# A change to a kernel

A Trainium2 kernel in Tile. Each change is traced through the code before it is run; then its result is given, and at the end why.

## The inputs

From the reference program:

~~~python
D_MODEL = 2048
BATCH = 1
SEQ = 256
DEPTH = 2
DIFF_HEADS = 8
DIFF_HEAD_DIM = 64
DIFF_WIDTH = DIFF_HEADS * 2 * DIFF_HEAD_DIM
PARTIAL_ROPE_DIM = DIFF_HEAD_DIM // 4
MLA_HEADS = 8
MLA_Q_RANK = 512
MLA_KV_RANK = 256
MLA_NOPE_DIM = 128
MLA_ROPE_DIM = 64
MLA_V_DIM = 128
MLA_WIDTH = MLA_HEADS * MLA_V_DIM
IN_SIZES = (DIFF_WIDTH, DIFF_WIDTH, DIFF_WIDTH, MLA_Q_RANK, MLA_KV_RANK, MLA_ROPE_DIM, D_MODEL, D_MODEL)
IN_COLS = 3 * DIFF_WIDTH + MLA_Q_RANK + MLA_KV_RANK + MLA_ROPE_DIM + 2 * D_MODEL
D_FF = -((-8 * D_MODEL) // (3 * 256)) * 256
PLE_DIM = 256
ROPE_THETA = 500000.0
Q_BLOCK = 128
NORM_EPS = 1e-6
SUBLN_EPS = 1e-5
kernel_name = 'hybrid_diffattn_mla_gated_encoder'
_drawn_inputs = setup_inputs
def setup_inputs(seed: int = 0) -> dict:
    key = jax.random.key(seed)
    ks = iter(jax.random.split(key, 32))
    f32 = jnp.float32
    def w(shape, fan_in):
        return jax.random.normal(next(ks), shape, f32) * (fan_in ** -0.5)
    def gain(shape):
        return 1.0 + 0.02 * jax.random.normal(next(ks), shape, f32)
    x = jax.random.normal(next(ks), (BATCH, SEQ, D_MODEL), f32)
    p = jax.random.normal(next(ks), (DEPTH, BATCH, SEQ, PLE_DIM), f32)
    offsets = jax.random.randint(next(ks), (BATCH, 1), 0, SEQ, dtype=jnp.int32)
    positions = jnp.arange(SEQ, dtype=jnp.int32)[None, :] + offsets
    return {
        'x': x,
        'p': p,
        'positions': positions,
        'g_mix': gain((DEPTH, D_MODEL)),
        'w_in': w((DEPTH, D_MODEL, IN_COLS), D_MODEL),
        'lambda_q1': 0.1 * jax.random.normal(next(ks), (DEPTH, DIFF_HEAD_DIM), f32),
        'lambda_k1': 0.1 * jax.random.normal(next(ks), (DEPTH, DIFF_HEAD_DIM), f32),
        'lambda_q2': 0.1 * jax.random.normal(next(ks), (DEPTH, DIFF_HEAD_DIM), f32),
        'lambda_k2': 0.1 * jax.random.normal(next(ks), (DEPTH, DIFF_HEAD_DIM), f32),
        'g_subln': gain((DEPTH, 2 * DIFF_HEAD_DIM)),
        'g_q_latent': gain((DEPTH, MLA_Q_RANK)),
        'w_q_up': w((DEPTH, MLA_Q_RANK, MLA_HEADS * (MLA_NOPE_DIM + MLA_ROPE_DIM)), MLA_Q_RANK),
        'g_kv_latent': gain((DEPTH, MLA_KV_RANK)),
        'w_kv_up': w((DEPTH, MLA_KV_RANK, MLA_HEADS * (MLA_NOPE_DIM + MLA_V_DIM)), MLA_KV_RANK),
        'w_branch_diff': w((DEPTH, DIFF_WIDTH, D_MODEL), DIFF_WIDTH),
        'w_branch_mla': w((DEPTH, MLA_WIDTH, D_MODEL), MLA_WIDTH),
        'w_out': w((DEPTH, D_MODEL, D_MODEL), D_MODEL),
        'g_ffn': gain((DEPTH, D_MODEL)),
        'w_gate_up': w((DEPTH, D_MODEL, 2 * D_FF), D_MODEL),
        'w_down': w((DEPTH, D_FF, D_MODEL), D_FF),
        'w_ple_in': w((DEPTH, PLE_DIM, D_MODEL), PLE_DIM),
        'g_ple': gain((DEPTH, D_MODEL)),
        'w_ple_gate': w((DEPTH, D_MODEL, D_MODEL), D_MODEL),
        'g_final': gain((D_MODEL,)),
    }
def setup_inputs(seed=0):
    import zlib
    import numpy as np
    out = dict(_drawn_inputs(seed))
    spreads = {}
    factors = {'g_mix': 3.196,
     'g_subln': 5.048,
     'g_q_latent': 8.0,
     'g_kv_latent': 8.0,
     'g_ffn': 3.364,
     'g_ple': 153.422,
     'g_final': 23.891}
    for name, (base, spread) in spreads.items():
        noise = np.random.default_rng([zlib.crc32(name.encode()), seed]).standard_normal(out[name].shape)
        drawn = base * np.exp(spread * noise) if base else spread * noise
        out[name] = jnp.asarray(drawn.astype(out[name].dtype))
    for name, factor in factors.items():
        out[name] = (out[name] * factor).astype(out[name].dtype)
    return out
~~~

## The kernel

This version passes the check below. Parts that the changes do not touch are left out, as marked.

~~~python
import itertools
import math
from contextlib import ExitStack
import numpy as np
import concourse.bass as bass
import concourse.tile as tile
from concourse import mybir
from concourse._compat import with_exitstack
from concourse.masks import make_identity
F32 = mybir.dt.float32
F32R = mybir.dt.float32r
I32 = mybir.dt.int32
AF = mybir.ActivationFunctionType
ALU = mybir.AluOpType
AX = mybir.AxisListType
P = 128
T = 256
DM = 2048
NC = DM // P
DEPTH = 2
DH = 8
MH = 8
QR = 512
KVR = 256
DFF = 5632
NF = DFF // P
PLE = 256
THETA = 500000.0
EPS = 1e-6
SUB_EPS = 1e-5
MLA_SCALE = (128 + 64) ** -0.5
FF_PARTS = ((0, 14), (14, 28), (28, 44))
PT = 8
W_BUFS = 4
WARM = 8
BOTH = 14
PAD = 96 - 64 - 8
STEP = 48
GAPS = {("fa", 0): (8, 0), ("fc", 0): (48, 0), ("fa", 7): (0, 16)}
KR_GAP = 56
DIFF_SCALE = 0.125
NARROW_AT = 4
FIRST = 7
LATE = 3
PLACES = {24: ["N0"], 59: ["S0", "N1"], 112: ["S1", "T0"], 124: ["O0"], 148: ["S2", "T1"], 160: ["O1"], 176: ["S3", "T2"], 188: ["O2"], 210: ["S4", "T3"], 222: ["O3"], 234: ["S5", "T4"],
          240: ["O4"], 256: ["R0", "T5"], 268: ["S6", "O5"], 297: ["S7", "T6", "F0"], 337: ["O6", "T7"], 361: ["O7"], 416: ["S8"], 424: ["F4"], 428: ["F5"],
          432: ["F6", "S9"], 438: ["F7", "T8"], 480: ["S10", "T9"], 495: ["O9"]}
NO_SYNC = mybir.DependencyInfo(mybir.DependencyClass.NoSync, mybir.DependencyReason.DATA)
TWO_PI = 2.0 * math.pi
C1 = 6.28125
C2 = float(np.float32(math.floor((TWO_PI - C1) * 2.0**20) / 2.0**20))
C3 = float(np.float32(TWO_PI - C1 - C2))
ROUND = 12582912.0
PI_IN = float(np.nextafter(np.float32(math.pi), np.float32(0)))
@with_exitstack
def encoder(ctx, tc, x, p, positions, cols, lams, wq, wk, wv, wcq, wckv, wkr, wga, wgb,
            w_q_up, w_kn, w_v, w_bd, w_bm, w_out, w_gate, w_up, w_down, w_pin, w_pg, rope_c, out):
    nc = tc.nc
    V, A, PE = nc.vector, nc.scalar, nc.tensor
    PSUM = bass.MemoryType.PSUM
    pool = lambda name, bufs=1, **k: ctx.enter_context(tc.tile_pool(name=name, bufs=bufs, **k))
    const = pool("const")
    wts = pool("wts")
    tmp = pool("tmp")
    stat = pool("stat")
    ps_mm = pool("ps_mm", 4, space=PSUM)
    ps_s = pool("ps_s", 2, space=PSUM)
    ps_at = pool("ps_at", 2, space=PSUM)
    def scratch(tag, bufs, n=T):
        return tmp.tile([P, n], F32, tag=tag, name=tag, bufs=bufs)
    def bank(ps=ps_at, tag="at", name="at", shape=(P, 2 * T)):
        return ps.tile(list(shape), F32, tag=tag, name=name)
    def tt(o, a, b, op):
        return V.tensor_tensor(out=o, in0=a, in1=b, op=op)
    def stt(o, a, s, b, op0, op1):
        return V.scalar_tensor_tensor(out=o, in0=a, scalar=s, in1=b, op0=op0, op1=op1)
    def ts(o, a, s1, s2, op0, op1=ALU.bypass):
        return V.tensor_scalar(out=o, in0=a, scalar1=s1, scalar2=s2, op0=op0, op1=op1)
    ua = [const.tile([P, 2 * T], F32R, name=f"ua{j}") for j in range(NC)]
    ub = [const.tile([P, 2 * T], F32R, name=f"ub{j}") for j in range(NC)]
    def slot(name):
        def at(j, dt=F32):
            before, behind = GAPS.get((name, j), (0, 0))
            t = const.tile([P, before + 2 * T + behind], dt, tag=f"{name}{j}", name=f"{name}{j}")
            return t[:, before : before + 2 * T].rearrange("p (c t) -> p c t", c=2)
        return at
    fa, fb, fc = slot("fa"), slot("fb"), slot("fc")
    def operand(t):
        return t.rearrange("p c t -> p (c t)")
    xT = const.tile([P, NC, T], F32, name="xT")
    gcol = const.tile([P, cols.shape[1] + PAD], F32, name="gcol")[:, : cols.shape[1]]
    rc = const.tile([P, rope_c.shape[1]], F32, name="rc")
    nc.scalar.dma_start(gcol, cols)
    off = {}
    at = 0
    for name, n in COLS:
        off[name] = at
        at += n
    def g(name, i=0):
        return gcol[:, off[name] + i : off[name] + i + 1]
    ident = const.tile([P, P], F32, name="ident")
    make_identity(nc, ident)
    ones_r = const.tile([P, P], F32R, name="ones")
    ones = ones_r.bitcast(F32)
    V.memset(ones, 1.0)
    times = const.tile([P, 6], F32, name="times")
    for k, value in enumerate((4.0 / DM, -4.0 / DM, 4.0 * EPS, -4.0 * EPS, -0.5)):
        nc.gpsimd.memset(times[:, k : k + 1], value)
    halves = rc[:, 4 : 4 + P]
    aside = [fa(j) for j in range(5)]
    posi = aside[0][:, 0, :].bitcast(I32)
    posf = aside[0][:, 1, :]
    got = []
    def tables():
        V.tensor_copy(posf, posi)
        for i, name in enumerate("pm"):
# ... lines 117 to 127 left out
            cs = const.tile([P, T], F32, name="cos_" + name)
            sn = const.tile([P, T], F32, name="sin_" + name)
# ... lines 130 to 134 left out
    neg_lam = const.tile([P, DEPTH], F32, name="neg_lam")
    gsub = const.tile([P, DEPTH], F32, name="gsub")
    lam_s = const.tile([P, DEPTH, 2], F32, name="lam_s")
    lam_in = tmp.tile([P, 2, T], F32, tag="E", name="lam_in", bufs=2).rearrange("p l (f d) -> p l f d", f=4)
    def small_loads():
        for o, i in (
            (rc, rope_c),
            (posi, positions.to_broadcast([P, T])),
            (lam_in, lams.to_broadcast([P, DEPTH * 256]).rearrange("p (l f d) -> p l f d", l=DEPTH, f=4)),
        ):
            tc.keep_in_program_order(nc.sync.dma_start(o, i))
    def lambdas():
        prs = fb(2)
        for i in range(DEPTH):
            lam_init = 0.8 - 0.6 * math.exp(-0.3 * i)
            pr = prs[:, i, :128].rearrange("p (f d) -> p f d", f=2)
            tt(pr, lam_in[:, i, 0:2, :], lam_in[:, i, 2:4, :], ALU.mult)
            V.tensor_reduce(out=lam_s[:, i, :], in_=pr, axis=AX.X, op=ALU.add)
            A.activation(lam_s[:, i, :], lam_s[:, i, :], AF.Exp)
            tt(neg_lam[:, i : i + 1], lam_s[:, i, 1:2], lam_s[:, i, 0:1], ALU.subtract)
            ts(neg_lam[:, i : i + 1], neg_lam[:, i : i + 1], -lam_init, None, ALU.add)
            ts(gsub[:, i : i + 1], g("g_subln", i), 1.0 - lam_init, None, ALU.mult)
    def piece(src, n, high=0, low=0):
        w = wts.tile([P, PT * P], F32, tag="w32", name="w32", bufs=W_BUFS)
        lo = wts.tile([P, PT * P + 64], F32R, tag="wlo", name="wlo", bufs=3)[:, low : low + PT * P]
        if not step:
            step.append(wts.tile([P, STEP], F32, tag="step", name="step", bufs=1))
            nc.gpsimd.memset(step[0], 0.0)
        hi = wts.tile([P, PT * P + 64], F32R, tag="whi", name="whi", bufs=3)[:, high : high + PT * P]
# ... lines 164 to 170 left out
        for k in range(len(srcs)):
            s = slice(k * m, (k + 1) * m)
            last_split[:] = A.activation(hi[:, s], w[:, s], AF.Copy), tt(lo[:, s], w[:, s], hi[:, s].bitcast(F32), ALU.subtract)
        if chores:
            with after_splits():
                chores.pop(0)()
        return hi, lo
    def squared(c):
        for j in range(c // 2, c // 2 + 2):
            sq0.append(fb(j))
            A.activation(sq0[j], xT[:, 2 * j : 2 * j + 2, :], AF.Square)
            if j:
                tt(sq0[0], sq0[0], sq0[j], ALU.add)
    last_split, last_mm, chores, sq0, step, blocks, ordered, recent, late = [], [], [], [], [], [], [], [], []
    narrow_first = []
    def after_splits():
        stack = ExitStack()
        for i in last_split:
            stack.enter_context(tc.issue_after(i.ins))
        return stack
    def emit(acc, hi, lo, at, us, first, last, inside=None):
        for j, u in enumerate(us):
            s, start, stop = slice((at + j) * P, (at + j + 1) * P), first and j == 0, last and j == len(us) - 1
            lead = PE.matmul(acc, hi[:, s], u, start=start, stop=False)
            if inside and inside[0] == j:
                with tc.issue_after(lead.ins):
                    inside[1]()
            rest = PE.matmul(acc[:, T:], lo[:, s], u[:, :T], start=False, stop=stop)
            if blocks:
                behind(lead.ins, blocks[-1][1])
                behind(rest.ins, lead.ins)
            if ordered:
                blocks.append((lead.ins, rest.ins))
            if late and j == LATE:
                pair_, = late
                behind(pair_[0], recent[0][1])
                behind(pair_[1], pair_[0])
                behind(lead.ins, pair_[1])
                late.clear()
            recent[:] = [(lead.ins, rest.ins)]
            if inside and inside[0] == j:
                tc.keep_in_program_order(rest)
    def product(src, us, inside=None, new=False):
        acc = bank(ps_mm, "mm", "mm")
        n = len(us)
        for a in range(0, n, PT):
            m = min(PT, n - a)
            hi, lo = piece(src[:, a * P : (a + m) * P], m)
            emit(acc, hi, lo, 0, us[a : a + m], a == 0, a + m == n, inside and (inside[0] - a, inside[1]))
        if new:
            late[:] = recent
        return acc
    def pair(src, us):
        n = len(us)
        hi, lo = piece(src.rearrange("n p m -> p n m"), 2 * n)
        for j in range(2):
            acc = bank(ps_mm, "mm", "mm")
            emit(acc, hi, lo, j * n, us, True, True)
            yield acc
    def joined(acc, o=None):
        t = scratch("join", 3)
        A.activation(t, acc[:, T:], AF.Copy)
        o = scratch("a", 4) if o is None else o
        tt(o, acc[:, :T], t, ALU.add)
        return o
    def split(u, src, gain=None):
        hi, lo = u[:, :T], u[:, T:]
        if gain is None:
            return A.activation(hi, src, AF.Copy), tt(lo, src, hi.bitcast(F32), ALU.subtract)
        return A.activation(hi, src, AF.Copy, scale=gain), stt(lo, src, gain, hi.bitcast(F32), ALU.mult, ALU.subtract)
    def rsqrt(src, n, eps, width):
        v, y, a = (stat.tile([P, 2 * DH], F32, tag="r" + s, name="r" + s, bufs=2)[:, :width] for s in "vya")
        ts(v, src, 1.0 / n, eps, ALU.mult, ALU.add)
        ts(y.bitcast(I32), v.bitcast(I32), -0.5, 1597463007.0, ALU.mult, ALU.add)
        for _ in range(3):
            stt(a, y, -0.5, y, ALU.mult, ALU.mult)
            tt(a, a, v, ALU.mult)
            stt(y, a, 1.5, y, ALU.add, ALU.mult)
        return y
    def rsqrt_column(src, y, tag):
        c = stat.tile([P, 2], F32, tag="c" + tag, name="c" + tag, bufs=1)
        z = stat.tile([P, 1], F32, tag="z" + tag, name="z" + tag, bufs=1)
        h = stat.tile([P, 1], F32, tag="h" + tag, name="h" + tag, bufs=1)
        yield stt(c, times[:, :2], src, times[:, 2:4], ALU.mult, ALU.add)
        yield nc.gpsimd.tensor_tensor(out=z, in0=c[:, 0:1], in1=times[:, 4:5], op=ALU.pow)
        yield stt(h, z, c[:, 1:2], z, ALU.mult, ALU.mult)
        yield stt(y, h, 3.0, z, ALU.add, ALU.mult)
    def square_into(acc, src, first):
        if first:
            A.activation(acc, src, AF.Square)
        else:
            sq = scratch("sq", 2)
            A.activation(sq, src, AF.Square)
            tt(acc, acc, sq, ALU.add)
    def in_parts(sums):
        u = stat.tile([P, 2 * T], F32R, tag="sums", name="sums", bufs=1)
        split(u, sums)
        return u
    def row_norm(u, together=False):
        s = bank()
        for j in range(2):
            i = PE.matmul(s[:, :T], ones_r, u[:, j * T : (j + 1) * T], start=j == 0, stop=j == 1)
            if together:
                tc.keep_in_program_order(i)
        v, a = (scratch("sh", 2) for _ in range(2))
        y = stat.tile([P, T], F32, tag="row", name="row", bufs=2)
        ts(v, s[:, :T], 1.0 / DM, EPS, ALU.mult, ALU.add)
# ... lines 278 to 283 left out
    def column(row):
        t = scratch("sh", 2)
        c = stat.tile([P, 2], F32, tag="rcol", name="rcol", bufs=1)
        for b in range(2):
            tt(t[:, b * P : (b + 1) * P], row[:, b * P : (b + 1) * P], ident, ALU.mult)
        V.tensor_reduce(out=c, in_=t.rearrange("p (b t) -> p b t", b=2), axis=AX.X, op=ALU.add)
        return c
    def norm(sums, n):
        s = bank()
        for j, a in enumerate(sums):
            for b in range(2):
                PE.matmul(s[:, b : b + 1], a[:, b * P : (b + 1) * P], ones[:, 0:1], start=j + b == 0, stop=j + b == len(sums))
        return rsqrt(s[:, 0:2], n, EPS, 2)
    def spread(col, behind):
        s, group = bank(), []
        for b in range(2):
            i = PE.matmul(s[:, b * P : (b + 1) * P], col[:, b : b + 1].to_broadcast([P, P]), ident, start=b == 0, stop=b == 1)
            group.append(i.ins)
            if behind:
                tc.keep_in_program_order(i)
        groups["N"].append(group)
        row = stat.tile([P, T], F32, tag="row", name="row", bufs=2)
        i = A.activation(row, s[:, :T], AF.Copy)
        if behind:
            with tc.issue_after(i.ins):
                A.activation(stat.tile([P, 2], F32, tag="table", name="table", bufs=1), ones[:, 0:2], AF.Exp)
        return row
    def normed(sums, *products):
        rows, parts = [], in_parts(sums)
        inside = (), (2, lambda: rows.append(row_norm(parts, True))), None
        got = [joined(product(w, us, i, i is inside[0])) for (w, us), i in zip(products, inside)]
        return rows[0], got
    def squares():
        return stat.tile([P, T], F32, tag="ssq", name="ssq", bufs=2)
    def stream(us, gain):
        acc = squares()
        def add(c):
            split(us[c], xT[:, c, :], g(gain, c))
            square_into(acc, xT[:, c, :], c == 0)
        return acc, add
    def accumulate(n, acc):
        tt(xT[:, n, :], xT[:, n, :], acc[:, :T], ALU.add)
        tt(xT[:, n, :], xT[:, n, :], acc[:, T:], ALU.add)
    krs = [const.tile([P, gap + 2 * T], F32R, name=f"kr{j}")[:, gap:] for j, gap in enumerate((KR_GAP, 0))]
    for t in krs:
        nc.gpsimd.memset(t.bitcast(F32), 0.0)
    def halves_of_pair():
        rows = [slice(64 * j, 64 * j + 64) for j in range(2)]
        return [(rows[j], rows[1 - j], slice(j * T, (j + 1) * T)) for j in range(2)]
    def twice(o, a, scale=1.0):
        A.activation(o.rearrange("p (h t) -> p h t", h=2), a.rearrange("p (h t) -> p h t", h=1).to_broadcast([P, 2, T]), AF.Copy, scale=scale)
        return halves_of_pair()
    def stacked(o, a, scale=None):
        for s, other, t in twice(o, a, scale or 1.0):
            if scale is None:
                tt(o[other, t], a[s], o[s, t].bitcast(F32), ALU.subtract)
            else:
                stt(o[other, t], a[s], scale, o[s, t].bitcast(F32), ALU.mult, ALU.subtract)
    def cleared(rest):
        for _, other, t in halves_of_pair():
            nc.gpsimd.memset(rest[other, t].bitcast(F32), 0.0)
    def mirrored(o, rest, a):
        for s, other, t in twice(o, a):
            tt(rest[s, t], a[s], o[s, t].bitcast(F32), ALU.subtract)
            A.activation(o[other, t], o[s, t].bitcast(F32), AF.Copy)
    def rotated(a, c_, s_, o=None):
        if o is None:
            r = bank()[:, :T]
            groups["R"].append([PE.matmul(r, halves, a, start=True, stop=True).ins])
        else:
            r = a
        t = scratch("sh", 2)
        V.stream_shuffle(t, r, SWAP16)
        tt(t, t, s_, ALU.mult)
        tt(a, r, c_, ALU.mult)
        tt(a, a, t, ALU.add)
        if o is None:
            hi, rest = krs
            A.activation(hi[:, :T], a, AF.Copy)
            for j in range(2):
                s, t = slice(64 * j, 64 * j + 64), slice(j * T, (j + 1) * T)
                tt(rest[s, t], a[s], hi[s, :T].bitcast(F32), ALU.subtract)
        else:
            stacked(o, a)
    def narrow(src, us):
        acc = bank(ps_mm, "mm", "mm")
        w = wts.tile([P, PT * P], F32, tag="w32", name="w32", bufs=W_BUFS)
        nc.sync.dma_start(w, src)
        w = w.rearrange("p (c m) -> p c m", m=64)
        for a in range(0, NC, PT):
            both = wts.tile([P, PT * P + 64], F32R, tag="whi", name="whi", bufs=3)[:, : PT * P]
            hi, lo = (both.rearrange("p (c f m) -> p c f m", f=2, m=64)[:, :, f, :] for f in range(2))
            part = w[:, a : a + PT, :]
            A.activation(hi, part, AF.Copy)
            tt(lo, part, hi.bitcast(F32), ALU.subtract)
            for j in range(PT):
                i = PE.matmul(acc, both[:, j * P : (j + 1) * P], us[a + j], start=a + j == 0, stop=a + j == NC - 1)
                if a + j == 0:
                    narrow_first[:] = [i.ins]
        return acc
    def three(q, k):
        return [(q[:, :T], k[:, T:]), (q[:, T:], k[:, :T]), (q[:, :T], k[:, :T])]
    def scores(*maps):
# ... lines 387 to 390 left out
        for j, b in steps_:
            for S, pairs in reversed(list(zip(Ss, maps))):
                q, k = pairs[j]
                one = len(maps) == 1
                start, stop = j == 0 and (one or b == 0), j == len(pairs) - 1 and (one or b == 1)
                group.append(PE.matmul(S[:, b, :], q[:, b * P : (b + 1) * P], k, start=start, stop=stop).ins)
        groups["S"].append(group)
        return Ss
    def exps(S, E, scale=1.0):
        nm, sm, rs = (stat.tile([P, 2], F32, tag=t, name=t, bufs=4) for t in ("nm", "sm", "rsum"))
        V.tensor_reduce(out=nm, in_=S, axis=AX.X, op=ALU.max, negate=True)
        if scale != 1.0:
            ts(nm, nm, scale, None, ALU.mult)
        for b in range(2):
            last_exp[0] = first = A.activation(E[:, b, :], S[:, b, :], AF.Exp, bias=nm[:, b : b + 1], scale=scale, accum_out=sm[:, b : b + 1])
            if not first_exp:
                first_exp.append(first.ins)
        V.reciprocal(out=rs, in_=sm)
        return rs
    def turned(W, parts=False):
        tp, group = bank(shape=(P, 2, T)), []
        for kb in range(2):
            for b in range(2):
                group.append(PE.transpose(tp[:, kb, b * P : (b + 1) * P], W[:, b, kb * P : (kb + 1) * P], ident).ins)
        groups["T"].append(group)
        if len(step) == 1:
            step.append(tmp.tile([P, 16], F32, tag="gap", name="gap", bufs=1))
            nc.gpsimd.memset(step[1], 0.0)
        wt = [tmp.tile([P, 2, T], F32R if parts else F32, tag="wt", name="wt", bufs=4) for _ in range(1 + parts)]
        A.activation(wt[0], tp, AF.Copy)
        if not parts:
            return wt[0]
        tt(wt[1], tp, wt[0].bitcast(F32), ALU.subtract)
        return wt
    def head(vals, kb, h):
        return vals[:, kb, h // 4, (h % 4) * P : (h % 4 + 1) * P]
    def weights(tag="E", dt=F32):
        return tmp.tile([P, 2, T], dt, tag=tag, name=tag, bufs=2)
    groups = {k: [] for k in "NSTOFR"}
    def behind(late, early):
        tc.add_manual_dep(late, early.name, NO_SYNC, reason="order of matmuls")
    def place(block, names):
        lead, rest = blocks[block]
        parts = [lead, *(i for name in names for i in groups[name[0]][int(name[1:])])]
        for early, late in zip(parts, parts[1:]):
            behind(late, early)
        behind(rest, parts[-1])
        behind(blocks[block + 1][0], parts[-1])
    last_exp = [None]
    first_exp = []
    SWAP16 = [(j + 16) % 32 for j in range(32)]
    ROPE16 = [(j + 8) if j < 8 else (j - 8) if j < 16 else j for j in range(32)]
    def first_chunk(into, u, hi, lo):
        for parts in (((hi, 0), (hi, T)), ((lo, 0),)):
            for b in range(2):
                for w, t in parts:
                    tc.keep_in_program_order(PE.matmul(into[b], u[:, t + b * P : t + (b + 1) * P], w, start=w is hi and t == 0, stop=False))
    def values(src, us, load=None):
        vals = stat.tile([P, 2, 2, 512], F32, tag="vals", name="vals", bufs=1)
        n = len(us)
        order = [(half, a, 2) for half in range(2) for a in range(0, n, 2)]
        if load:
            order = [(None, a, 1) for a in range(BOTH)] + [(half, BOTH, n - BOTH) for half in range(2)]
        banks = {}
        for half, a, m in order:
            if a == 0:
                for k in (0, 1) if half is None else (half,):
                    banks[k] = [bank(ps_mm, "mm", "mmv") for _ in range(2)]
            if load and not half:
                load(a, m)
            if half is None:
                hi, lo = piece([src[k][:, a * 512 : (a + 1) * 512] for k in range(2)], 8, 32, 16)
            else:
                hi, lo = piece(src[half][:, a * 512 : (a + m) * 512], 4 * m, 32, 16)
            for j in range(2 if half is None else m):
                k, c = (j, a) if half is None else (half, a + j)
                s = slice(j * 512, (j + 1) * 512)
                if load and c == 0:
                    first_chunk(banks[k], us[0], hi[:, s], lo[:, s])
                    continue
                for b in range(2):
                    xh = us[c][:, b * P : (b + 1) * P]
                    xl = us[c][:, T + b * P : T + (b + 1) * P]
                    PE.matmul(banks[k][b], xh, hi[:, s], start=c == 0, stop=False)
                    PE.matmul(banks[k][b], xl, hi[:, s], start=False, stop=False)
                    last_mm[:] = [PE.matmul(banks[k][b], xh, lo[:, s], start=False, stop=c == n - 1)]
            if half or a + m < n:
                yield
            if a + m == n:
                for b in range(2):
                    A.activation(vals[:, b, half, :], banks[half][b], AF.Copy)
                if not half:
                    yield vals
    A.activation(lam_s[:, 0, :], ones[:, 0:2], AF.Copy)
    warm = bank()
    preset = nc.const_aps.tensor(1.0, [P, P], F32)
    for _ in range(WARM):
        PE.matmul(warm[:, :P], preset, preset, start=True, stop=True)
    def load(c, m):
        tc.keep_in_program_order(nc.sync.dma_start(xT[:, c : c + m, :], x[:, c : c + m, :]))
        for j in range(c, c + m):
            split(ua[j], xT[:, j, :], g("g_mix0", j))
        if c == 0:
            tc.keep_in_program_order(V.memset(xT[:, 2, 0:1], 0.0))
    making, chunk = tables(), [0]
    for L in range(DEPTH):
        steps = values(wv[L], ua, None if L else load)
        for vd in steps:
            if L == 0:
                at = chunk[0]
                chunk[0] += 1
                if at == 3:
                    small_loads()
                if at < BOTH:
                    with after_splits():
                        if at % 4 == 3:
                            squared(at - 3)
                        elif at > 4:
                            next(making, None)
                    continue
                with after_splits():
                    squared(NC - 4)
                    tt(sq0[0][:, 0, :], sq0[0][:, 0, :], sq0[0][:, 1, :], ALU.add)
                    parts_ = in_parts(sq0[0][:, 0, :])
                    next(steps)
                    R = row_norm(parts_)
                    rcol = column(R)
                    for _ in making:
                        pass
                    lambdas()
                cos_p, sin_p, cos_m, sin_m = got
                break
            if L:
                parts_ = in_parts(acc)
                next(steps)
                R = row_norm(parts_)
                next(steps)
                rcol = column(R)
                break
        for v in steps:
            vd = vd if v is None else v
        for b in range(2):
            ts(vd[:, b], vd[:, b], rcol[:, b : b + 1], None, ALU.mult)
        cr, sr, crm, srm = (t[:, j, :] for t in (fc(0), fc(1)) for j in range(2))
        for o, t in ((cr, cos_p), (sr, sin_p), (crm, cos_m), (srm, sin_m)):
            tt(o, t, R, ALU.mult)
        qk = [(operand(fa(h, F32R)), ub[NC - 2 + h % 2], ub[h]) for h in range(DH)]
        for _, _, rest in qk:
            cleared(rest)
        def queries_keys(h, *inside):
            for which, w in enumerate((wq, wk)):
                a = joined(product(w[L, h], ua, inside=inside[which] if inside else None))
                if h == 2 and not which:
                    behind(first_exp[0], last_split[0].ins)
                sh = scratch("sh", 2)
                V.stream_shuffle(sh, a, ROPE16)
                tt(sh, sh, sr, ALU.mult)
                tt(a, a, cr, ALU.mult)
                tt(a, a, sh, ALU.add)
                if which:
                    mirrored(*qk[h][1:], a)
                else:
                    stacked(qk[h][0], a, DIFF_SCALE)
        cq, ckv = ub[8:12], ub[12:14]
        qn, kn, qr = [], [], ub[14:]
        def latent(us, w, raws):
            ss = squares()
            for c in range(len(us)):
                tt(raws[c], joined(product(w[L, c], ua)), R, ALU.mult)
                square_into(ss, raws[c], c == 0)
            return ss
        def latent_norm(us, gain, raws, col, behind=False):
            rl = spread(col, behind)
            for c in range(len(us)):
                stt(raws[c], raws[c], g(f"{gain}{L}", c), rl, ALU.mult, ALU.mult)
                split(us[c], raws[c])
        def keys_up(n):
            for acc in pair(w_kn[L, n : n + 2], ckv):
                kn.append(operand(fb(len(kn), F32R)))
                split(kn[-1], joined(acc))
        def queries_up(n):
            for acc in pair(w_q_up[L, n : n + 2], cq):
                if n < MH:
                    qn.append(operand(fa(len(qn), F32R)))
                    split(qn[-1], joined(acc))
                else:
                    if n > MH:
                        qr.append(operand(fc(len(qr) - 2, F32R)))
                    at = qr[len(qr) - 1] if n > MH else qr[ropes[0]]
                    rotated(joined(acc), cos_m, sin_m, at)
                    ropes[0] += 1
        ropes = [0]
        raws = [t[:, m, :] for t in (fb(5), fb(6), fb(7)) for m in range(2)]
        rq, rkv = raws[:4], raws[4:]
        skv = latent(ckv, wckv, rkv)
        sq = latent(cq, wcq, rq)
        lcols = []
        def norm_and_latent(sq):
            lcols.append(norm([sq], QR))
            latent_norm(ckv, "g_kv_latent", rkv, lcols[0], True)
        first_exp.clear()
        ordered.append(L)
        for group in groups.values():
            group.clear()
        queries_keys(0, (8, lambda: lcols.append(norm([skv], KVR))), (8, lambda: norm_and_latent(sq)))
        queries_keys(1, None, (11, lambda: latent_norm(cq, "g_q_latent", rq, lcols[1])))
        def beside():
            for h in range(2, DH):
                if h < 6:
                    keys_up(2 * h - 4)
                elif h == 7:
                    rotated(joined(narrow(wkr[L], ua)), crm, srm)
                yield
                queries_keys(h)
                yield
            for n in (0, 8, 2, 10):
                if n == 8:
                    settle(0)
                gate(wga, gate_a, next(todo))
                queries_up(n)
                yield
            settle(4)
            for n in (4, 6):
                gate(wga, gate_a, next(todo))
                queries_up(n)
            gate(wga, gate_a, next(todo))
        def gate(w, store, n):
            tt(store(n), joined(product(w[L, n], ua)), R, ALU.mult)
        def gate_a(n):
            if n < FIRST:
                return gate_tile(n)
            if n % 2 == 0 or n == FIRST:
                gas.append(fa(n // 2))
            return gas[-1][:, n % 2, :]
        def gate_tile(n):
            if n == len(early):
                early.append(scratch("sq", 2) if n < 2 else scratch("sig", 2) if n < 4 else stat.tile([P, T], F32, tag=f"early{n}", name=f"early{n}", bufs=1))
            return early[n]
        def gate_b(n):
            if n % 2 == 0:
                gbs.append(fb(n // 2))
            return gbs[n // 2][:, n % 2, :]
        gas, gbs, early = [], [], []
        todo = iter(range(2 * NC))
        def fill_gate():
            n = next(todo)
            gate(*((wga, gate_a, n) if n < NC else (wgb, gate_b, n - NC)))
        def sigmoid(sg):
            si = A.activation(sg, sg, AF.Sigmoid)
            tc.add_manual_dep(si.ins, last_exp[0].ins.name, NO_SYNC, reason="one change of tables")
        fill = beside()
        od, ods = [], ub[:8]
        ssd = stat.tile([P, 2 * DH], F32, tag="ssd", name="ssd", bufs=1)
        def diff_weights(h):
            q, k, rest = qk[h]
            E = [weights(), weights("E1")]
            cuts = [slice(c * T, (c + 1) * T) for c in range(2)]
            r = [exps(S, e) for S, e in zip(scores(*([(q[:, t], k[:, t]), (q[:, t], rest[:, t])] for t in cuts)), E)]
            ts(r[1], r[1], neg_lam[:, L : L + 1], None, ALU.mult)
            for b in range(2):
                A.activation(E[0][:, b, :], E[0][:, b, :], AF.Copy, scale=r[0][:, b : b + 1])
                stt(E[0][:, b, :], E[1][:, b, :], r[1][:, b : b + 1], E[0][:, b, :], ALU.mult, ALU.add)
            return E[0]
        def diff_out(h, W):
            wt = turned(W)
            yield
            o, group = bank(), []
            for b in range(2):
                for kb in range(2):
                    group.append(PE.matmul(o[:, b * P : (b + 1) * P], wt[:, kb, b * P : (b + 1) * P], head(vd, kb, h), start=kb == 0, stop=kb == 1).ins)
            groups["O"].append(group)
            f = fa(h)
            od.append(f[:, 0, :])
            A.activation(od[h], o[:, :T], AF.Copy)
            for b in range(2):
                A.activation(f[:, 1, :P], od[h][:, b * P : (b + 1) * P], AF.Square, accum_out=ssd[:, 2 * h + b : 2 * h + b + 1])
        def settle(h0):
            rd = rsqrt(ssd[:, 2 * h0 : 2 * h0 + 8], P, SUB_EPS, 8)
            for h in range(h0, h0 + 4):
                t, group = bank(), []
                for b in range(2):
                    o, j = od[h][:, b * P : (b + 1) * P], 2 * (h - h0) + b
                    A.activation(o, o, AF.Copy, scale=rd[:, j : j + 1])
                    group.append(PE.transpose(t[:, b * P : (b + 1) * P], o, ident).ins)
                groups["F"].append(group)
                split(ods[h], t[:, :T], gsub[:, L : L + 1])
        def pipelined(weigh, put, heads, step):
            W = weigh(0)
            for h in range(heads):
                step()
                nxt = weigh(h + 1) if h + 1 < heads else None
                out = put(h, W)
                next(out)
                step()
                next(out, None)
                W = nxt
        pipelined(diff_weights, diff_out, DH, lambda: next(fill, None))
        for _ in fill:
            pass
        vm, = (v for v in values(w_v[L], ckv) if v is not None)
        oms = ub[8:]
        def mla_weights(h):
            E = weights()
            t = slice(h % 2 * T, (h % 2 + 1) * T)
            S, = scores(three(qn[h], kn[h]) + [(qr[h // 2][:, t], krs[1][:, t]), (qr[h // 2][:, t], krs[0][:, :T])])
            r = exps(S, E, MLA_SCALE)
            for b in range(2):
                ts(E[:, b, :], E[:, b, :], r[:, b : b + 1], None, ALU.mult)
            return E
        def mla_out(h, W):
            v = head(vm, slice(None), h)
            vs = weights("E1", F32R)
            vh, vl = vs[:, :, :P], vs[:, :, P:]
            A.activation(vh, v, AF.Copy)
            tt(vl, v, vh.bitcast(F32), ALU.subtract)
            wh, wl = turned(W, True)
            yield
            o, group = bank(), []
            for kb in range(2):
                for j, (a, b) in enumerate(((vh, wh), (vh, wl), (vl, wh))):
                    group.append(PE.matmul(o[:, :T], a[:, kb, :], b[:, kb, :], start=kb + j == 0, stop=kb + j == 3).ins)
            groups["O"].append(group)
            split(oms[h], o[:, :T])
        pipelined(mla_weights, mla_out, MH, fill_gate)
        for block, names in PLACES.items():
            place(block, names)
        behind(narrow_first[0], groups["T"][NARROW_AT][-1])
        ordered.clear()
        blocks.clear()
        for n in todo:
            gate(wgb, gate_b, n - NC)
        ms, merged = ua, []
        for n in range(NC):
            ga = early[n] if n < FIRST else gas[n // 2 - FIRST // 2][:, n % 2, :]
            gb = gbs[n // 2][:, n % 2, :]
            with ExitStack() as stack:
                if n > 1:
                    stack.enter_context(tc.issue_after(merged[n - 2].ins))
                sigmoid(ga)
                sigmoid(gb)
            yd = joined(product(w_bd[L, n], ods))
            tt(yd, yd, ga, ALU.mult)
            ym = joined(product(w_bm[L, n], oms, new=n == 0))
            tt(ym, ym, gb, ALU.mult)
            tt(yd, yd, ym, ALU.add)
            merged.append(split(ms[n], yd)[0])
        acc, add = stream(ub, f"g_ffn{L}")
        for n in range(NC):
# ... lines 739 to 741 left out
        pT, es = ua[14:], []
        raw = fb(0)
        nc.scalar.dma_start(raw, p[L])
        for c in range(2):
            split(pT[c], raw[:, c, :])
        for part, (f0, f1) in enumerate(FF_PARTS):
            for f in range(f0, f1):
                a = pre.pop(0) if pre else joined(product(w_gate[L, f], ub))
                tt(a, a, R, ALU.mult)
                s = scratch("sig", 2)
                A.activation(s, a, AF.Sigmoid)
                tt(a, a, s, ALU.mult)
# ... lines 754 to 770 left out
        if final:
            acc = squares()
            def add(n):
                square_into(acc, xT[:, n, :], n == 0)
                A.activation(xT[:, n, :], xT[:, n, :], AF.Copy, scale=g("g_final", n))
        else:
            acc, add = stream(ua, f"g_mix{L + 1}")
        for n in range(NC - 2 * final):
            a = pre.pop(0) if pre else joined(product(w_pg[L, n], ub))
            tt(a, a, R, ALU.mult)
            s = scratch("sig", 2)
            A.activation(s, a, AF.Sigmoid)
            tt(s, s, es[n // 2][:, n % 2, :], ALU.mult)
            tt(xT[:, n, :], xT[:, n, :], s, ALU.add)
            add(n)
    def halves_of(t):
        return t.rearrange("p (h t) -> p h t", h=2)
# ... lines 788 to 790 left out
    def matmul(*args, **kw):
        return tc.keep_in_program_order(PE.matmul(*args, **kw))
    for n in ends:
        parts[n] = [piece(w_pg[L, n][:, a * P : (a + PT) * P], PT) for a in (0, PT)]
        m = banks[n, 0] = bank(ps_mm, "mm", "mm")
        for j, u in enumerate(ub):
            w, (hi, lo) = slice(j % PT * P, (j % PT + 1) * P), parts[n][j // PT]
            if j < whole[n]:
                matmul(m, hi[:, w], u, start=j == 0, stop=False)
            else:
                matmul(halves_of(m)[:, :, :P], hi[:, w], halves_of(u)[:, :, :P], start=False, stop=False)
            matmul(m[:, T:], lo[:, w], u[:, :T], start=False, stop=j == NC - 1)
    for n in ends:
        m = banks[n, 1] = bank(ps_mm, "mm", "mm")
        for j in range(whole[n], NC):
            w = slice(j % PT * P, (j % PT + 1) * P)
            matmul(halves_of(m[:, :T]), parts[n][j // PT][0][:, w], halves_of(ub[j])[:, :, P:], start=j == whole[n], stop=j == NC - 1)
        tiles_[n] = [scratch(tag, bufs) for tag, bufs in (("join", 3), ("a", 4), ("sig", 2))]
    gains = []
    sqs = [scratch("sq", 2) for _ in range(2)]
    cols_ = [stat.tile([P, 1], F32, tag=f"fin{b}", name=f"fin{b}", bufs=1) for b in range(2)]
    def features(n, b):
# ... lines 813 to 816 left out
        if b == 0:
            A.activation(rest if first else rest[:, :P], m[:, T:] if first else m[:, T : 3 * P], AF.Copy)
            if first:
                yield tt(rest, m[:, :T], rest, ALU.add)
# ... lines 821 to 832 left out
        if b == 0 and not first:
            with tc.issue_after(sigmoid_.ins):
                A.activation(rest[:, P:], m[:, 3 * P :], AF.Copy)
        yield tt(s, s, es[n // 2][:, n % 2, t], ALU.mult)
        x_ = xT[:, n, t]
        i = tt(x_, x_, s, ALU.add)
        A.activation(sqs[b][:, n % 2 * P : (n % 2 + 1) * P], x_, AF.Square)
        gains.append(A.activation(x_, x_, AF.Copy, scale=g("g_final", n)))
        yield i
    def transposed(b, q, into, c0=0, c1=4):
        for c in range(c0, c1):
            tc.keep_in_program_order(PE.transpose(into[:, c * P : (c + 1) * P], xT[:, 4 * q + c, b * P : (b + 1) * P], ident))
        return into
    def factors(b):
        s = bank()
        for j, a in enumerate((acc[:, b * P : (b + 1) * P], sqs[b][:, :P], sqs[b][:, P:])):
            matmul(s[:, 0:1], a, ones[:, 0:1], start=j == 0, stop=j == 2)
        return rsqrt_column(s[:, 0:1], cols_[b], f"fin{b}")
    def scaled(o, src, col, engine):
        if engine is A:
            return A.activation(o, src, AF.Copy, scale=col)
        return ts(o, src, col, None, ALU.mult)
    def rows():
        return wts.tile([P, PT * P], F32, tag="w32", name="w32", bufs=W_BUFS)
    def store(b, q, o):
        tc.keep_in_program_order(nc.sync.dma_start(out[b, :, q * 2 * T : (q + 2) * 2 * T], o))
    def S_bank():
        return operand(bank(ps_s, "S", "S", (P, 2, T)))
    def mm_bank():
        return bank(ps_mm, "mm", "mm")
    def steps(which, n):
        for _ in range(n):
            tc.keep_in_program_order(next(which))
    for _ in features(NC - 2, 0):
        pass
# ... lines 868 to 879 left out
    left, right = slice(0, 2 * T), slice(2 * T, 4 * T)
    with tc.issue_after(gains[-1].ins):
        for j in range(2):
            scaled(parts_[j][:, left], t0[2 * j], cols_[0], A)
# ... lines 884 to 892 left out
COLS = [("g_mix0", 16), ("g_mix1", 16), ("g_ffn0", 16), ("g_ffn1", 16), ("g_ple0", 16), ("g_ple1", 16), ("g_final", 16),
        ("g_q_latent0", 4), ("g_q_latent1", 4), ("g_kv_latent0", 2), ("g_kv_latent1", 2), ("g_subln", 2)]
LATENT_ORDER = [q // 32 * 16 + q % 16 + q % 32 // 16 * 32 for q in range(64)]
# ... lines 896 to 909 left out
def tiles(w):
    d, k, n = w.shape
    w = w.reshape(d, k // P, P, n // P, P).transpose(0, 3, 2, 1, 4)
    return np.ascontiguousarray(w).reshape(d, n // P, P, k)
def wide(w):
    d, k, n = w.shape
    w = w.reshape(d, k // P, P, n // 512, 512).transpose(0, 3, 2, 1, 4)
    return np.ascontiguousarray(w).reshape(d, n // 512, P, k // P * 512)
def columns(v):
    return v.reshape(-1, P).T
def laid_out(a):
# ... lines 921 to 925 left out
    kv = a["w_kv_up"].reshape(DEPTH, KVR, MH, 256)
    flat = lambda w: w.reshape(w.shape[0], w.shape[1], -1)
    named = {f"{n}{i}": a[n][i] for n in ("g_mix", "g_ffn", "g_ple", "g_q_latent", "g_kv_latent") for i in range(DEPTH)}
    named["g_final"] = a["g_final"]
    named["g_subln"] = a["g_subln"]
    return {
# ... lines 932 to 934 left out
        "cols": np.ascontiguousarray(np.concatenate([columns(named[n]) for n, _ in COLS], axis=1)),
        "lams": np.ascontiguousarray(np.stack([a["lambda_q1"], a["lambda_q2"], a["lambda_k1"], a["lambda_k2"]], axis=1).reshape(1, -1)),
        "wq": tiles(z[0]), "wk": tiles(z[1]), "wv": wide(z[2]), "wcq": tiles(z[3]), "wckv": tiles(z[4]),
        "wkr": np.ascontiguousarray(z[5][:, :, LATENT_ORDER].reshape(DEPTH, NC, P, 64).transpose(0, 2, 1, 3)).reshape(DEPTH, P, NC * 64), "wga": tiles(z[6]), "wgb": tiles(z[7]),
        "w_q_up": tiles(np.concatenate([flat(up[..., :128]), flat(up[..., 128:][..., LATENT_ORDER])], axis=2)),
        "w_kn": tiles(flat(kv[..., :128])), "w_v": wide(flat(kv[..., 128:])),
# ... lines 941 to 945 left out
def kernel(**inputs):
    import concourse.bacc as bacc
    from concourse.bass_utils import run_bass_kernel_spmd
    nc = bacc.Bacc("TRN2", target_bir_lowering=False, num_devices=1, dynamic_dma_scratch_size=8192)
    arrays, args = {}, []
    for name, a in laid_out(inputs).items():
        arrays[f"in_{name}"] = a
        args.append(nc.dram_tensor(f"in_{name}", a.shape, mybir.dt.from_np(a.dtype), kind="ExternalInput").ap())
    args.append(nc.dram_tensor("out_y", (2, P, DM), F32, kind="ExternalOutput").ap())
    with tile.TileContext(nc, schedule_with_timeline_sim=True) as tc:
        encoder(tc, *args)
    r = run_bass_kernel_spmd(nc, [arrays], core_ids=[0])
# ... lines 958 to 960 left out
~~~

## The check

Each version is built for the chip and then run in the instruction-level simulator with its race detector on. The run must end, and the outputs must be finite and agree with the reference within bounds. A version can fail by a data race, a semaphore race, a deadlock, NaN or inf, wrong values, a read of memory that it has not written, or a refusal by the build. The simulator fills memory that was never written with NaN and refuses most reads of bytes that still belong to an earlier tile. Tile gives a tile its slot at its first write; tiles of one tag take their slots in the order in which the code first writes them, while other ready work may be reordered; a deadlock over slots is found when the kernel is built. The race detector takes semaphore waits and drains, with what follows from them, as order. Queue order serves between TensorE's matmuls and transposes, except in the row-tile case below; on another engine it does not order a compute instruction's write after an earlier compute instruction's read, whatever the distance. It also counts as data races, when nothing orders them, two engines on one PSUM bank and 32-partition quadrant, reads included; two matmuls from different row tiles of one tiling mode into one bank and quadrant; and two Pool instructions in which different Q7 cores both read or both write the same 16 partitions, the cores being counted from each operand's start partition. A wait on an engine's compute instruction covers its earlier compute instructions. Most reads of SBUF or PSUM bytes last written under another tensor's name are refused, padding included.

## Change 1, to the kernel above

~~~diff
--- before.py
+++ after.py
@@ -42,8 +42,8 @@
 NARROW_AT = 4
 FIRST = 7
 LATE = 3
-PLACES = {24: ["N0"], 59: ["S0", "N1"], 112: ["S1", "T0"], 124: ["O0"], 148: ["S2", "T1"], 160: ["O1"], 176: ["S3", "T2"], 188: ["O2"], 210: ["S4", "T3"], 222: ["O3"], 234: ["S5", "T4"],
-          240: ["O4"], 256: ["R0", "T5"], 268: ["S6", "O5"], 297: ["S7", "T6", "F0"], 337: ["O6", "T7"], 361: ["O7"], 416: ["S8"], 424: ["F4"], 428: ["F5"],
+PLACES = {24: ["N0"], 59: ["S0", "N1"], 112: ["S1", "T0"], 124: ["O0"], 148: ["S2", "T1"], 160: ["O1"], 180: ["S3", "T2"], 192: ["O2"], 210: ["S4", "T3"], 222: ["O3"], 234: ["S5", "T4"],
+          240: ["O4"], 256: ["R0", "T5"], 268: ["S6", "O5"], 302: ["S7", "T6", "F0"], 337: ["O6", "T7"], 361: ["O7"], 416: ["S8"], 424: ["F4"], 428: ["F5"],
           432: ["F6", "S9"], 438: ["F7", "T8"], 480: ["S10", "T9"], 495: ["O9"]}
 NO_SYNC = mybir.DependencyInfo(mybir.DependencyClass.NoSync, mybir.DependencyReason.DATA)
 TWO_PI = 2.0 * math.pi
@@ -560,7 +560,8 @@
                 square_into(ss, raws[c], c == 0)
             return ss
         def latent_norm(us, gain, raws, col, behind=False):
-            rl = spread(col, behind)
+            normalized(us, gain, raws, spread(col, behind))
+        def normalized(us, gain, raws, rl):
             for c in range(len(us)):
                 stt(raws[c], raws[c], g(f"{gain}{L}", c), rl, ALU.mult, ALU.mult)
                 split(us[c], raws[c])
@@ -580,11 +581,11 @@
                     rotated(joined(acc), cos_m, sin_m, at)
                     ropes[0] += 1
         ropes = [0]
-        raws = [t[:, m, :] for t in (fb(5), fb(6), fb(7)) for m in range(2)]
-        rq, rkv = raws[:4], raws[4:]
+        rkv = [t[:, m, :] for t in (fb(7),) for m in range(2)]
+        rq = [stat.tile([P, T], F32, tag=f"early{n}", name=f"early{n}", bufs=1) for n in range(4, FIRST)] + [scratch("sig", 2)]
         skv = latent(ckv, wckv, rkv)
         sq = latent(cq, wcq, rq)
-        lcols = []
+        lcols, lrows = [], []
         def norm_and_latent(sq):
             lcols.append(norm([sq], QR))
             latent_norm(ckv, "g_kv_latent", rkv, lcols[0], True)
@@ -593,7 +594,7 @@
         for group in groups.values():
             group.clear()
         queries_keys(0, (8, lambda: lcols.append(norm([skv], KVR))), (8, lambda: norm_and_latent(sq)))
-        queries_keys(1, None, (11, lambda: latent_norm(cq, "g_q_latent", rq, lcols[1])))
+        queries_keys(1, None, (11, lambda: lrows.append(spread(lcols[1], False))))
         def beside():
             for h in range(2, DH):
                 if h < 6:
@@ -603,15 +604,20 @@
                 yield
                 queries_keys(h)
                 yield
+            gate(wga, gate_a, next(todo))
+            with after_splits():
+                normalized(cq, "g_q_latent", rq, lrows[0])
             for n in (0, 8, 2, 10):
                 if n == 8:
-                    settle(0)
+                    settle(0, pieces)
                 gate(wga, gate_a, next(todo))
+                pieces = [last_split[0].ins]
                 queries_up(n)
+                pieces.append(last_split[0].ins)
                 yield
             settle(4)
+            gate(wga, gate_a, next(todo))
             for n in (4, 6):
-                gate(wga, gate_a, next(todo))
                 queries_up(n)
             gate(wga, gate_a, next(todo))
         def gate(w, store, n):
@@ -664,13 +670,16 @@
             A.activation(od[h], o[:, :T], AF.Copy)
             for b in range(2):
                 A.activation(f[:, 1, :P], od[h][:, b * P : (b + 1) * P], AF.Square, accum_out=ssd[:, 2 * h + b : 2 * h + b + 1])
-        def settle(h0):
+        def settle(h0, pieces=()):
             rd = rsqrt(ssd[:, 2 * h0 : 2 * h0 + 8], P, SUB_EPS, 8)
             for h in range(h0, h0 + 4):
                 t, group = bank(), []
                 for b in range(2):
                     o, j = od[h][:, b * P : (b + 1) * P], 2 * (h - h0) + b
-                    A.activation(o, o, AF.Copy, scale=rd[:, j : j + 1])
+                    with ExitStack() as stack:
+                        if pieces:
+                            stack.enter_context(tc.issue_after(pieces[(h - h0) // 2]))
+                        A.activation(o, o, AF.Copy, scale=rd[:, j : j + 1])
                     group.append(PE.transpose(t[:, b * P : (b + 1) * P], o, ident).ins)
                 groups["F"].append(group)
                 split(ods[h], t[:, :T], gsub[:, L : L + 1])
~~~

### Trace

1. The hunks in order.
   - `PLACES`: S3/T2 move from block 176 to 180, O2 from 188 to 192, S7/T6/F0 from 297 to 302. These are NoSync edges among TensorE groups that use banks of tags `S` and `at`.
   - `latent_norm` is divided into `spread` plus `normalized`.
   - `raws`: `rkv` becomes the halves of `fb(7)`. `rq` becomes tags `early4`, `early5`, `early6` (bufs 1) and one `sig` (bufs 2). `lrows` is new.
   - `queries_keys(1, ...)` now only spreads the second row.
   - `beside`: one gate and `normalized(cq, ...)` come ahead of the loop, `pieces` is collected, and one gate moves from the last loop to before it.
   - `settle` takes `pieces` and issues its ACT scaling behind them.

2. Gate count against `FIRST = 7`. Old: four in the loop, two in `for n in (4, 6)`, one last, so seven. New: one ahead, four in the loop, one after `settle(4)`, one last, so seven. Indices 0..6 all go through `gate_tile`, and `fill_gate` starts at 7 as before.

3. Block numbers. Each `emit` step adds one block once `ordered` is set.
   - q0, k0, q1, k1 give 0-63. `keys_up(0)` is 64-67, head 2 is 68-99, and heads 3, 4, 5 end at 135, 171, 207. Head 6 is 208-239 and head 7 is 240-271; `narrow` adds none.
   - New tail: gate0 272-287, gate1 288-303, queries_up(0) 304-311, gate2 312-327, up(8) 328-335, gate3 336-351, up(2) 352-359, gate4 360-375, up(10) 376-383, gate5 384-399, up(4) 400-407, up(6) 408-415, gate6 416-431.
   - The total before the MLA gates is 432 in both versions, so every place from 432 on keeps its block.

4. Do the group indices still exist? `spread` runs twice after `group.clear()`, at k0 step 8 (block 24) and k1 step 11 (block 59). N0 and N1 keep their numbers. S, T, O, R and F are appended by unchanged code in unchanged relative order.

5. S3/T2 at 180.
   - S3 reads q3 and k3, from blocks 104-135. T2 reads W2, made from S2 at 148.
   - Does anything before 180 wait for S3? k5 goes to `ub[15]`, last read by S3, but k5 comes from blocks 192-207. k4 goes to `ub[14]`, freed by S2 at 148.
   - The `at` order O1 (160), T2 (180), O2 (192), T3 (210) is the code's order. O2 needs only T2's ACT copy. No edge points backwards.

6. S7, T6, F0 at 302, step 14 of gate1.
   - S7 reads k7 in `ub[15]`, from blocks 256-271. T6 reads W6, from S6 at 268.
   - F0 reads `od[0]`, scaled by `rd`, which needs `ssd[:, 0:8]` from O0..O3, the last at 222.
   - The scaling is also behind `pieces[0]`, the ACT split of gate1's second weight piece, which feeds blocks 296-303. Can that split wait for 302? Its `whi` slot (bufs 3) is the one gate0's first piece left, last read at block 279, or a free one. It precedes lead 296 and waits for nothing at 302. No cycle.

7. F1, F2, F3 are not placed. F1 uses `pieces[0]`. F2 and F3 use `pieces[1]`, the split for queries_up(0), whose `whi` slot frees by block 287.
   - The code order of `at` tiles is T6, F0, F1, F2, F3, O6 (337), T7 (337), O7 (361). Does another `at` tile come between? `rotated` in `queries_up` is given `o`, so it takes `r = a` and no bank.
   - F1..F3 need nothing after block 311, so they can finish before O6.

8. `pieces` as Python. Call 13 of the generator runs n=0, assigns `[last_split[0].ins]`, then appends after `queries_up(0)`. Call 14 runs n=8 and `settle(0, pieces)`, so the name is bound with two entries; `(h - h0) // 2` gives 0, 0, 1, 1. Both entries are ACT instructions and the scaled copy is ACT, so `issue_after` applies. `settle(4)` gets the empty tuple and skips the edge.

9. qn against od. `qn[0]` takes tag `fa0` while `od[0]` holds it.
   - The code writes `qn[0]` in call 13 and reads `od[0]` in call 14, so its slot comes only after the settle copy and the transposes.
   - The product is 304-307; F0 is at 302, earlier, so the wait is met. `qn[1]` waits for F1, which does not depend on `qn[1]`. While waiting they hold two of four `a` tiles, and F0/F1 take no `a` tile.
   - `qn[4..7]` wait for F4..F7 at 424, 428, 432, 438 and can fill all four `a` slots after block 415. gate6 ends at 431 in its own `mm` bank, and its `joined` needs one `a`, freed after F4 at 424. That resolves.

10. Who writes `cq`? `ub[8:12]` is now written by `normalized` after gate0 instead of inside k1. Its first reader is queries_up(0) at 304, later in the code, so Tile gives a read-after-write wait. Any reader between? The q/k rests use `ub[0..7]`, k uses `ub[14]` and `ub[15]`, `ckv` is `ub[12:14]`. None.

11. Lifetime of the second row. Tag `row` has bufs 2: R holds one slot, the first spread row is freed after the ckv normalization, and the second takes that slot until `normalized`. The next `row` tile is written only in the later `row_norm`. `lcols[1]` is read by the spread at its old position, before any `settle` rewrites tag `ry`.

12. Tags `early4..6`. `latent` writes all T columns of each `rq[c]` before `square_into` reads them. `normalized` is the last access, and gates 4, 5, 6 write new tiles of those tags afterwards. In layer 1, layer 0's `early` tiles end with the merge, before the new `latent`.
    - `sig`: `rq[3]` holds one slot, gate2 takes the other, gate3 takes `rq[3]`'s after `normalized`, which is ahead of both gates in the code. No tile waits on a later reader.
    - `sq`: gate0 and gate1 take it after the squares of `latent` have gone. Nothing asks for `sq` before the merge.

13. `fb(7)`. `rkv` is freed by `latent_norm` inside k0; `kn[7]` takes `fb7` in `keys_up(6)`, blocks 172-175. `fb5` and `fb6` are simply idle until `kn[5]` and `kn[6]`. `raws[4:]` had exactly `fb(7)`'s two halves, so shapes match.

14. Rotary parts. `qr[0]` and `qr[1]` overwrite `ub[14]` and `ub[15]` after products 328-335; their last diff readers S6 (268) and S7 (302) come first. `fc(0)` and `fc(1)` for up(10) come after every reader of `cr`, `sr`, `crm`, `srm`.

15. Operands and space. `normalized` is VectorE with three SBUF operands from partition 0 plus ACT copies, the same forms as before. The Trainium skill's page "VectorE: DVE Perf Modes" ties the hang to SBUF inputs starting in different quadrants; none do. No tag grows and none is new. The added edges are only extra order within ACT or VectorE and replace no semaphore.

16. Weighing. Arithmetic is unchanged in both layers, since only the time of the cq normalization and the placement move. The riskiest new point is F0 inside block 302 with its scaling behind `pieces[0]`; it closes because that split feeds block 296. `scores` and `piece` are partly left out, but the diff does not alter them. The forecast is a pass, with a slot cycle as the leftover risk.

Verdict before the run: it passes the check (chance of passing: 85 in 100).

### Result

The version passed the check. It also gave the right result on a Trainium2 chip.

## Why change 1 passed

A near version deadlocked:

~~~text
DeadlockException: Deadlock detected!
Tile fb7_664 (needed by I-766, InstTensorTensor from kernel.py::74) is waiting for a slot of tag 'fb7' (without tag= or offset=, a tile's tag is its name) of pool 'const' (bufs=1); all of that tag's slots are held by fb7_663.
Tile whi_1147 (needed by I-1149, InstActivation from kernel.py::173) is waiting for a slot of tag 'whi' (without tag= or offset=, a tile's tag is its name) of pool 'wts' (bufs=3); all of that tag's slots are held by whi_1006, whi_1058, whi_1080.
[cut]
~~~

From that version to this one:

~~~diff
--- before.py
+++ after.py
@@ -582,6 +582,6 @@
                     ropes[0] += 1
         ropes = [0]
-        rkv = [fb(7)[:, m, :] for m in range(2)]
-        rq = [t[:, T:].bitcast(F32) for t in cq]
+        rkv = [t[:, m, :] for t in (fb(7),) for m in range(2)]
+        rq = [stat.tile([P, T], F32, tag=f"early{n}", name=f"early{n}", bufs=1) for n in range(4, FIRST)] + [scratch("sig", 2)]
         skv = latent(ckv, wckv, rkv)
         sq = latent(cq, wcq, rq)
@@ -605,5 +605,7 @@
                 queries_keys(h)
                 yield
-            normalized(cq, "g_q_latent", rq, lrows[0])
+            gate(wga, gate_a, next(todo))
+            with after_splits():
+                normalized(cq, "g_q_latent", rq, lrows[0])
             for n in (0, 8, 2, 10):
                 if n == 8:
@@ -615,6 +617,6 @@
                 yield
             settle(4)
+            gate(wga, gate_a, next(todo))
             for n in (4, 6):
-                gate(wga, gate_a, next(todo))
                 queries_up(n)
             gate(wga, gate_a, next(todo))
~~~

The easiest place to break is the pair of latent buffers. `fb(7)` is a call that makes a tile of tag `fb7` in pool `const`, which has one slot. In `rkv = [t[:, m, :] for t in (fb(7),) for m in range(2)]` the call runs once, so both halves belong to one tile. The kernel before the change did the same through `for t in (fb(5), fb(6), fb(7)) for m in range(2)`.

The near version wrote `[fb(7)[:, m, :] for m in range(2)]`, which calls it twice. `latent` writes `raws[0]` into `fb7_663`, then the VectorE product for `raws[1]` needs `fb7_664`. `fb7_663` cannot be released, because `stt(raws[c], ...)` reads it only after the norm, and the norm needs the sum of squares of both halves. The message names this pair: tag `fb7`, `bufs=1`, an `InstTensorTensor`, slot held by `fb7_663`. The `whi` wait is likely the products queued behind it.

The deciding rule, one slot held until the tile's last reader, comes from the message and the code. The other differing lines, `rq` moved out of `cq`, the two moved gates and the `after_splits()` around `normalized`, are not tied to that message; alone they were not run.

The trace in hindsight. The block recount agrees: gate1 is 288-303, queries_up(0) 304-311 and gate6 416-431, with seven gates before and after. Step 13 decided the `fb7` question only in part. It matched the two halves in shape and found `kn[7]` at 172-175, but never said that the new comprehension calls `fb(7)` once. The pass settles for the build the leftover doubt of a slot cycle, including F0 at 302 behind `pieces[0]` and the `a` tiles around F4 at 424. The partly left-out `piece` underlies the `whi` argument of steps 6 and 7, though its allocations are printed.

To carry over. When a change rewrites how views of a single-slot tile are built, count how often the allocating call runs inside the comprehension: two calls make two tiles, and the second waits for the last reader of the first.
